# A change to a kernel

A Trainium2 kernel in raw Bass. Each change is traced through the code before it is run; then its result is given, and at the end why.

## The inputs

From the reference program:

~~~python
D_MODEL = 2048
BATCH = 1
SEQ = 256
DEPTH = 1
HEAD_DIM = 128
N_Q_HEADS = 8
N_KV_HEADS = 2
GQA_GROUP = N_Q_HEADS // N_KV_HEADS
ATTN_WIDTH = N_Q_HEADS * HEAD_DIM
KV_WIDTH = N_KV_HEADS * HEAD_DIM
WINDOW = 128
BLOCK = 128
SPAN = BLOCK + 2 * WINDOW
N_BUCKETS = 32
MAX_DISTANCE = 128
POOL_SIZES = (2, 4, 8, 16)
N_POOL_GROUPS = len(POOL_SIZES)
POOL_WIDTH = D_MODEL // 2
POOL_GROUP_WIDTH = POOL_WIDTH // N_POOL_GROUPS
SPLIT_WIDTHS = (ATTN_WIDTH, KV_WIDTH, KV_WIDTH, ATTN_WIDTH, POOL_WIDTH, POOL_WIDTH)
SPLIT_POINTS = tuple(int(s) for s in np.cumsum(SPLIT_WIDTHS)[:-1])
IN_WIDTH = int(sum(SPLIT_WIDTHS))
N_BRANCHES = 2
EPS = 1e-6
NEG_INF = -1e30
HEAD_DIM_A = 64
HQ_A = 16
HKV_A = 4
GQA_GROUP_2 = HQ_A // HKV_A
ROPE_THETA = 10000.0
H_B = 4
DK_B = D_MODEL // 2 // H_B
DV_B = D_MODEL // H_B
GK_RANK = 16
GK_NORMALIZER = 16.0
CHUNK = 64
D_FF = ((8 * D_MODEL // 3 + 255) // 256) * 256
CONV_WIDTH = 3
Q_A = HQ_A * HEAD_DIM_A
KV_A = HKV_A * HEAD_DIM_A
def setup_inputs(seed=0):
    out = dict(first_inputs(seed))
    for name, value in second_inputs(seed + 1).items():
        if name != "x":
            out[name + "_2"] = value
    return out
def setup_inputs(seed=0):
    import zlib
    import numpy as np
    out = dict(_drawn_inputs(seed))
    spreads = {}
    factors = {'rel_bias_table': 8.0,
     'pre_norm_g': 8.0,
     'post_norm_g': 8.0,
     'attn_sink': 8.0,
     'pool_scale': 8.0,
     'w_branch_attn': 4.642,
     'b_merge': 8.0,
     'mix_norm_pre_2': 5.105,
     'mix_norm_post_2': 8.0,
     'attn_sinks_2': 64.0,
     'b_gk_2': 4.331,
     'gla_norm_2': 8.0,
     'ffn_norm_pre_2': 21.434,
     'ffn_norm_post_2': 34.958,
     'conv_b_2': 21.545}
    for name, (base, spread) in spreads.items():
        noise = np.random.default_rng([zlib.crc32(name.encode()), seed]).standard_normal(out[name].shape)
        drawn = base * np.exp(spread * noise) if base else spread * noise
        out[name] = jnp.asarray(drawn.astype(out[name].dtype))
    for name, factor in factors.items():
        out[name] = (out[name] * factor).astype(out[name].dtype)
    return out
~~~

## The kernel

This version passes the check below. Parts that the changes do not touch are left out, as marked.

~~~python
from contextlib import ExitStack
import numpy as np
import concourse.bass as bass
from concourse import mybir
F32 = mybir.dt.float32
F32R = mybir.dt.float32r
I32 = mybir.dt.int32
ALU = mybir.AluOpType
ACT = mybir.ActivationFunctionType
AX = mybir.AxisListType
P = 128
T = 256
D = 2048
# ... lines 14 to 19 stand in the diff
HEADS1, KV1 = 8, 2
HEADS2, KV2, HD2 = 16, 4, 64
GH, DK, DV, CH = 4, 256, 512, 64
NC = T // CH
FF = 5632
FT = FF // P
POOLS = (2, 4, 8, 16)
PADW = 8
LINE = 512
def t5_bucket(rel):
    half, exact = 16, 8
# ... lines 31 to 67 left out
class Group:
    def __init__(self, w, col, step, slabs, operand, evac, tiles=QUAD, chunks=QUAD, bank0=0, **kw):
        self.w, self.col, self.step, self.slabs, self.operand, self.evac = w, col, step, slabs, operand, evac
        self.tiles, self.chunks, self.bank0, self.kw = tiles, chunks, bank0, kw
        self.cols = tiles * P
        self.size = chunks * self.cols
class Segment:
    def __init__(self, name, bodies, groups, hooks=None, late=None, mod=None, pre=(), post=()):
        self.name, self.bodies, self.groups, self.hooks, self.late = name, bodies, groups, hooks or {}, late or {}
        self.mod, self.pre, self.post = mod, pre, post
        self.slabs = sum(g.slabs for g in groups)
        self.tiles = sum(g.tiles for g in groups)
        self.list = [(g, s) for g in groups for s in range(g.slabs)]
def build(nc, A, out):
    ctx = ExitStack()
    with ctx:
        base = nc.sbuf_base + (-nc.sbuf_base) % 64
        KB = 1024
# ... lines 86 to 93 left out
        WST = at("w_stage", [P, 4, SLAB], F32, take(32 * KB))
# ... lines 95 to 100 left out
        PROJ = at("proj", [P, 60, T], F32, o_proj)
# ... lines 102 to 104 left out
        MST = at("mod_stage", [P, 2, D // 2], F32, o_mod)
# ... lines 106 to 117 left out
        COL = at("columns", [P, 680], F32, take(2720))
        MODV = at("mod_cols", [P, 9 * KT], F32, take(576))
        AFF = at("affine_cols", [P, 3 * KT], F32, take(192))
# ... lines 121 to 134 left out
        X = [psum(f"extra{m}") for m in range(4)]
        names = {}
        def sem(name):
            if name not in names:
                names[name] = ctx.enter_context(nc.semaphore(name))
            return names[name]
        resid = nc.dram_tensor("resid", [KT, P, T], F32, kind="Internal").ap()
# ... lines 142 to 149 left out
        col, packs, at_row, at_col = {}, [[]], 0, 0
# ... lines 151 to 160 left out
        NP = len(packs)
        pack_rows = [sum(n for _, _, n in p) for p in packs]
        ROWS = proj_tile("vector_rows", [P, NP, P], F32, 40)
        XTOK = proj_tile("x_tokens", [P, 2, D], F32, 0)
        XT0 = 16
        OHOT = proj_tile("onehot", [33, LINE], F32, 48)
        TABX = proj_tile("table_ext", [33, HEADS1], F32, 50)
        TABB = proj_tile("table_wide", [33, P], F32, 51)
        LINEB = proj_tile("line_rows", [P, 2, LINE], F32, 52)
        def vec_src(name):
            if name.startswith("conv_w") and name != "conv_w_2":
                return A["conv_w_2"][0, int(name[-1]), :].rearrange("(t p) -> t p", p=P)
            a = A[name]
            return a[0].rearrange("(t p) -> t p", p=P)
        w_in, w_merge = A["w_in"][0], A["w_merge"][0]
        w_in2 = A["w_in_2"][0]
        gp = lambda c, w=w_in, s=512, tile=None: Group(w, c, s, 4, "main", "proj", tile=c // P if tile is None else tile)
        attn_hooks = lambda o, a: {o + s: [(f"attn{s + 1}", a)] for s in range(4)}
        attn_late = lambda o, a: {o + 3: [("attn5", a)]}
        segs = []
# ... lines 181 to 185 left out
        segs[-1].groups[0].kw["tile_step"] = 12
        segs.append(Segment("gate_p1", 1, [gp(4096)], mod=(2, 2, 14), post=[("mod_end", 2), ("silu1", 0), ("v1", 0)]))
        for kv in range(2):
            arg = dict(blk=1, kv=kv, first=4 * kv)
            segs.append(Segment(f"merge{kv}", 4, [Group(w_merge, 2048 * kv, 512, 4, "main", "gate", bias=col["b_merge"] + 16 * kv,
                                                        slot=16 * kv)],
                                hooks=attn_hooks(0, arg), late=attn_late(0, arg), mod=(3, 2, 8 * kv), post=[("mod_end", 3)] if kv else []))
        segs.append(Segment("branch1", 4, [
            Group(A["w_branch_attn"][0], 0, 512, 2, "attn", "merge_a", n0=0),
            Group(A["w_branch_pool"][0], 0, 512, 2, "main", "merge_b", n0=0)], mod=(4, 2, 0), pre=[("poolmix", 0), ("prep_y", 1)]))
        segs.append(Segment("out1", 4, [Group(A["w_out"][0], 0, 512, 4, "main", "proj", tile=16)], mod=(4, 2, 8),
                            pre=[("prep_merged", 0)], post=[("mod_end", 4), ("resid", 0)]))
# ... lines 198 to 221 stand in the diff
                behind.update({0: [("conv", (1, -1, first))], 1: [("hid", (1, -1, first))]})
            segs.append(Segment(name, n, [Group(A["w_up_2"][0], 512 * first, 512, 4, "main", "ffn"),
                                          Group(A["w_up_2"][0], FF + 512 * first, 512, 4, "main", "ffn")], hooks=behind,
                                pre=[] if first else [("prep_h", 2)], post=[("last_hid", 0)] if first else []))
        for name, n, first in (("down", 3, 0), ("down_last", 1, 3)):
            segs.append(Segment(name, n, [Group(A["w_down_2"][0], P * (4 * first + j), 512, 4, "hid", "late", tiles=1,
                                                chunks=11, bank0=j, tile=4 * first + j) for j in range(4)],
                                post=[("resid", 2)] if first else []))
        s0 = t0 = m0 = g0 = n0 = b0 = 0
        for sg in segs:
# ... lines 232 to 239 left out
            n0 += sum(g.evac == "merge_b" for g in sg.groups) * sg.bodies
            assert sg.slabs % 4 == 0
        SLABS = s0
        MOD0_ROWS = 32
        mod_w = [(A["w_ada"][0], p) for p in range(3)] + [(A["w_mod_2"][0], p) for p in range(6)]
# ... lines 245 to 258 stand in the diff
            rows = sg.mod[1] if sg.mod else 0
            return {s: [r for r in range(rows) if r * sg.slabs // rows == s] for s in range(sg.slabs)} if rows else {}
        def repeat(eng, n, body):
            if n == 1:
                body(0)
            else:
                with eng.Fori(0, n) as i:
                    body(i)
        def positive(eng, s, value):
            if isinstance(value, int):
                if value > 0:
                    eng.wait_ge(s, value)
            else:
                eng.wait_ge(s, value)
        w_landed = [sem(f"slab_landed{s}") for s in range(4)]
        m_landed = [sem(f"mod_landed{s}") for s in range(2)]
        hi_made, lo_made, slab_used = sem("hi_made"), sem("lo_made"), sem("slab_used")
        bank_done, low_ready, evac_done = sem("bank_done"), sem("low_ready"), sem("evac_done")
        mod0_rows, mod_rows = sem("mod0_rows"), sem("mod_rows")
        macc_zero, mod_summed, modv_ready = sem("macc_zero"), sem("mod_summed"), sem("modv_ready")
        op_ready = sem("operand_ready")
        op_count = {}
        total = 0
        for name in ("prep_h0", "prep_y1", "prep_merged0", "prep_h1", "prep_y2", "prep_merged1", "prep_h2"):
            total += {"prep_y1": 2}.get(name, 4)
            op_count[name] = total
        seg_op = {"u0": ("prep_h0", 4), "branch1": ("prep_y1", 2), "out1": ("prep_merged0", 4), "gk": ("prep_h1", 4),
# ... lines 286 to 292 stand in the diff
        rden, probs_ready, pt_ready, pt_copied = sem("rden"), sem("probs_ready"), sem("pt_ready"), sem("pt_copied")
        av_ready, y_evac, y_hi, y_done = sem("av_ready"), sem("y_evac"), sem("y_hi"), sem("y_done")
        VTOK = proj_tile("v_tokens", [P, 2, T], F32, 10)
        KD = proj_tile("k_both_halves", [P, KV2, T], F32, 52)
        KB_ = proj_tile("k_head", [P, T], F32, 56)
        VS = proj_tile("v_head", [P, 2, HD2], F32, 57)
# ... lines 299 to 302 left out
        bias_cols = sem("bias_cols")
# ... lines 304 to 310 left out
        PU = proj_tile("pool_in", [P, 2, UPW], F32, 48)
# ... lines 312 to 335 left out
        ST = proj_tile("gla_state", [P, 2, DV], F32, 52)
# ... lines 337 to 343 stand in the diff
        xt_bank, xt_copied = sem("xt_bank"), sem("xt_copied")
        vec_t, vec_copied, c_ready = sem("vec_transposed"), sem("vec_copied"), sem("c_ready")
        line_col, line_mm, line_copied = sem("line_col"), sem("line_mm"), sem("line_copied")
        sq_ready, sq_used, sum_ready, x3_read, rs_ready = sem("sq_ready"), sem("sq_used"), sem("sum_ready"), sem("x3_read"), sem("rs_ready")
        scaled, affine, op_hi = sem("scaled"), sem("affine"), sem("operand_hi")
        r_scaled, new_x = sem("resid_scaled"), sem("new_x")
        pool_ready, pool_mixed, pool_out = sem("pool_ready"), sem("pool_mixed"), sem("pool_out")
        sg_made, sg_used, v_t, v_copied = sem("sigmoid_made"), sem("silu_made"), sem("v_transposed"), sem("v_copied")
        z_ready, z_copied, lnz, gcum = sem("z_ready"), sem("z_copied"), sem("lnz"), sem("gcum")
        sin_arg, sin_made, swapped, roped, k_dup = sem("sin_arg"), sem("sin_made"), sem("swapped"), sem("roped"), sem("k_dup")
        conv_in, conv_mid, conv_out = sem("conv_in"), sem("conv_mid"), sem("conv_out")
        conv_sig, ffn_gated, hid_val, hid_hi, hid_done = sem("conv_sig"), sem("ffn_gated"), sem("hid_val"), sem("hid_hi"), sem("hid_done")
        out_t, out_copied = sem("out_transposed"), sem("out_copied")
# ... lines 357 to 363 stand in the diff
            return g.kw["tile"] + m + i * g.kw.get("tile_step", QUAD)
# ... lines 365 to 377 left out
        def _(sp):
            def mod0(p, i, j):
                w, part = mod_w[p]
                n = 16 * p + 4 * i + j if isinstance(i, int) else i * 4 + (16 * p + j)
                if not isinstance(n, int) or n >= 4:
                    sp.wait_ge(mod0_rows, n - 3)
                src = w.rearrange("(c q) n -> c q n", q=P)[bass.ds(i * 4 + j, 1), :, part * D:(part + 1) * D]
                sp.dma_start(WST[:, j, :], src.squeeze(0)).then_inc(w_landed[j], 16)
            for j in range(4):
                mod0(0, 0, j)
            with sp.Fori(1, 4) as i:
                for j in range(4):
                    mod0(0, i, j)
# ... lines 391 to 420 stand in the diff
            nc.gpsimd.memset(SM[:, :], EPS).then_inc(const_set, 1)
            nc.gpsimd.memset(TABX[:, :], NEG).then_inc(line_set, 1)
            nc.gpsimd.memset(ROWS[:, :, :], 0.0).then_inc(vec_set, 1)
            nc.gpsimd.memset(MACC[:, :], 0.0).then_inc(macc_zero, 1)
            pool.dma_start(IDENT[:, :], A["k_ident"]).then_inc(start["const_in"], 16)
            pool.dma_start(SINK[:, 0:HEADS1], A["attn_sink"][0].partition_broadcast(P)).then_inc(start["const_in"], 16)
            pool.dma_start(SINK[:, HEADS1:], A["attn_sinks_2"][0].partition_broadcast(P)).then_inc(start["const_in"], 16)
            pool.dma_start(OHOT[:, :], A["k_onehot"]).then_inc(start["line_in"], 16)
            pool.wait_ge(line_set, 1)
            pool.dma_start(TABX[0:32, :], A["rel_bias_table"]).then_inc(start["line_in"], 16)
            pool.wait_ge(xt_copied, 8)
# ... lines 432 to 446 left out
            def stage(what, k):
                if what == "mod_end" and k < 8:
                    zero_acc(k)
                if what == "gla_gate":
                    pool.wait_ge(merge_tiles, 16)
                    pool.wait_ge(new_x, 4)
                    pool.dma_start(WGK[:, :], A["w_gk_up_2"][0]).then_inc(start["gk_in"], 16)
                    pool.dma_start(SCANM[:, :], A["k_scanmask"][0].partition_broadcast(P)).then_inc(start["gk_in"], 16)
                if what == "rope":
                    pool.wait_ge(gcum, 8)
                    pool.dma_start(PERM[:, :], A["k_perm"]).then_inc(start["rope_in"], 16)
                    pool.dma_start(INVF[:, :], A["k_invfreq"]).then_inc(start["rope_in"], 16)
                    pool.dma_start(POSI[:, :], A["positions_2"][0].partition_broadcast(P)).then_inc(start["rope_in"], 16)
                    pool.dma_start(BIAS[:, :, :].rearrange("q b n -> q (b n)"), A["k_mask2"]).then_inc(start["mask_in"], 16)
                if what == "resid":
                    if k < 2:
                        for j in range(4):
                            pool.wait_ge(new_x, 4 * k + j + 1)
                            pool.dma_start(resid[4 * j:4 * j + 4].rearrange("t q n -> q t n"),
                                           PROJ[:, 32 + 4 * j:36 + 4 * j, :]).then_inc(start["resid_stored"], 16)
# ... lines 467 to 482 left out
            for sg in segs:
# ... lines 484 to 488 left out
                    def body(i, sg=sg):
                        arg = sg.hooks[0][0][1]
                        u = unit(arg, i)
                        pool.wait_ge(start["lines_stored"], 16 * HEADS1)
                        pool.wait_ge(biased, u)
                        for b in range(2):
                            first = 255 - P * b
                            line = lines[bass.ds(u, 1), first:first + P * (LINE - 1)].squeeze(0)
                            pool.dma_start(BIAS[:, b, :], line.rearrange("(q k) -> q k", k=LINE - 1)[:, 0:T])\
                                .then_inc(bias_landed, 16)
                        store_gate(sg, sg.groups[0], i, 0)
# ... lines 500 to 508 left out
                    def body(i, sg=sg):
                        if sg.name == "gates2":
                            pool.wait_ge(gs["y"], i * 4)
                            pool.dma_start(OG[:, :, :], gates[1, bass.ds(i * 4 + 32, 4)].rearrange("t q n -> q t n"))\
                                .then_inc(gs["og_in"], 16)
                        for e, g in enumerate(sg.groups):
                            pool.wait_ge(evac_done, sg.tile0 + 4 * (e + 1) + i * sg.tiles)
                            slot = g.kw["slot"] + i * g.kw.get("slot_step", 4)
                            pool.dma_start(gates[1, bass.ds(slot, 4)].rearrange("t q n -> q t n"), GST[1][:, :, :])\
                                .then_inc(gate_stored, 16)
# ... lines 519 to 523 left out
                if sg.name in ("branch1", "branch2"):
# ... lines 525 to 529 left out
                    def body(i):
                        for n0_ in range(per):
                            n = i * per + n0_
                            pool.wait_ge(merge_tiles, (n + 4 * blk) * 4)
                            for half in range(2):
                                pool.dma_start(GL[:, half, :, :],
                                               gates[blk, bass.ds(n * 4 + 16 * half, 4)].rearrange("t q n -> q t n"))\
                                    .then_inc(gates_in, 16)
# ... lines 538 to 543 left out
        def _(act):
# ... lines 545 to 548 left out
                act.wait_ge(chain["act"], links[0])
            def activate(o, i_, f, **kw):
# ... lines 551 to 569 stand in the diff
                    return
                s1 = s + 1
                act.wait_ge(w_landed[s1 % 4], landed(sg, i, s1))
                g1 = sg.slab0 + s1 + i * sg.slabs
                positive(act, slab_used, g1 - 1)
                activate(WH[:, s1 % 2, 0:size], WST[:, s1 % 4, 0:size], ACT.Copy).then_inc(hi_made, 1)
            def evac_low(sg, i, g, e, m, t):
                if m == g.tiles - 1:
                    act.wait_ge(slab_used, sg.slab0 + sum(x.slabs for x in sg.groups[:e + 1]) + i * sg.slabs)
                else:
                    act.wait_ge(bank_done, sg.bank_base + sum(x.tiles - 1 for x in sg.groups[:e]) + m + 1 + i * sg.banks)
# ... lines 581 to 587 left out
            def norm(k, ready, src, src0):
# ... lines 589 to 598 left out
            def stage(what, k, sg):
# ... lines 600 to 651 left out
                if what == "v1" or what == "rope":
                    blk = 1 if what == "v1" else 2
# ... lines 654 to 669 left out
            def hook(name, arg, i):
                if name == "attn1":
                    u = unit(arg, i)
                    positive(act, scores_ready, u)
                    take_wait(30)
                    if arg["blk"] == 1:
                        q = PROJ[:, bass.ds(i + arg["first"], 1), :].squeeze(1)
# ... lines 677 to 687 stand in the diff
                    act.wait_ge(conv_out, b * 8 + 4)
                    activate(SG[:, :, :], CV[:, :, :], ACT.Sigmoid).then_inc(conv_sig, 1)
                if name == "hid":
# ... lines 691 to 693 left out
                    activate(HID[:, bass.ds(b * 4, 4), 0:T], CV[:, :, :], ACT.Copy).then_inc(hid_hi, 1)
                if name == "attn2":
# ... lines 696 to 698 left out
                    for a in range(nh):
                        for b in range(2):
# ... lines 701 to 707 stand in the diff
                if name == "attn4":
                    u = unit(arg, i)
                    act.wait_ge(pt_ready, u + 1)
                    positive(act, av_ready, u)
                    for a in range(n_heads(arg)):
                        ins = activate(PTS[:, a, :, :], X[2 + a][:, :].rearrange("q (b n) -> q b n", b=2), ACT.Copy)
                    ins.then_inc(pt_copied, 1)
# ... lines 715 to 740 left out
                if name == "gla7":
# ... lines 742 to 744 left out
                    activate(VF[:, :, :], PROJ[:, bass.ds(h * 4 + 28, 4), :], ACT.Square).then_inc(gs["sq"], 1)
                if name == "gla8":
                    h = i
                    act.wait_ge(gs["sum"], h + 1)
                    activate(RSH[:, :], X[0][:, 0:T], ACT.Sqrt, bias=EPSC, scale=1.0 / DV).then_inc(gs["rt"], 1)
                if name == "gla8":
                    h = i
# ... lines 752 to 758 stand in the diff
            for n, sg in enumerate(segs):
                for what, k in sg.pre:
                    stage(what, k, sg)
                def body(i):
                    s = 0
                    t = sg.tile0 + i * sg.tiles
                    for e, g in enumerate(sg.groups):
                        for q in range(g.slabs):
                            split_hi(sg, i, n, s)
                            for h in sg.hooks.get(s, ()):
                                hook(*h, i)
                            s += 1
                        if g.evac == "merge_a":
                            mg = sg.merge0 + g.kw["n0"] + i * (len(sg.groups) // 2)
                            act.wait_ge(gates_in, mg * 32 + 32)
                            activate(GL[:, :, :, :], GL[:, :, :, :], ACT.Sigmoid).then_inc(sig_ready, 1)
                        if "bias" in g.kw:
                            activate(BM[:, :], COL[:, bass.ds(i * 4 + g.kw["bias"], 4)], ACT.Copy).then_inc(bias_cols, 1)
                            act.wait_ge(bias_cols, i + (g.kw["slot"] // 4 + 1))
                        for m in range(g.tiles):
                            evac_low(sg, i, g, e, m, t + m)
                        t = t + g.tiles
                        for h in sg.late.get(s - 1, ()):
                            hook(*h, i)
# ... lines 783 to 786 left out
        def _(dve):
            links = [0]
            def link(ins):
                links[0] += 1
# ... lines 791 to 816 stand in the diff
                stt(MACC[:, :], WST[:, j, :], CSI[:, bass.ds(i * 4 + j, 1)], MACC[:, :], ALU.mult, ALU.add)\
                    .then_inc(mod0_rows, 1)
            def stage_mod_end(part):
                dve.wait_ge(mod_summed, part + 1)
                tt(MODV[:, part * KT:(part + 1) * KT], X[3][:, 0:KT], COL[:, mod_b[part]:mod_b[part] + KT], ALU.add)\
                    .then_inc(modv_ready, 1)
            dve.wait_ge(macc_zero, 1)
            dve.wait_ge(c_ready, 2)
# ... lines 825 to 831 left out
            def mod_row(sg, i, r):
                part, rows, first = sg.mod
                dve.wait_ge(macc_zero, part + 1)
                c = part_csi(part) + first + r
                for half in range(2):
                    n2 = sg.mod0 + 2 * r + half + i * (2 * rows)
# ... lines 838 to 989 left out
            def hook(name, arg, i):
# ... lines 991 to 1019 left out
                if name == "attn2":
# ... lines 1021 to 1025 left out
                    else:
                        dve.wait_ge(start["mask_in"], 16)
# ... lines 1028 to 1030 left out
                    dve.wait_ge(biased, u + 1)
                    nc.vector.tensor_reduce(MX[:, 0:2 * nh], SC[:, 0:nh, :, :].rearrange("q a b n -> q (a b) n"), AX.X,
# ... lines 1033 to 1039 stand in the diff
                if name == "attn3":
                    u = unit(arg, i)
# ... lines 1042 to 1052 left out
                if name == "attn5":
                    u = unit(arg, i)
                    dve.wait_ge(av_ready, u + 1)
                    if arg["blk"] == 1:
                        dve.wait_ge(sg_used, 1)
                        tt(YT[:, :], X[0][:, 0:T], PROJ[:, bass.ds(i + (12 + arg["first"]), 1), :].squeeze(1), ALU.mult)\
                            .then_inc(y_evac, 1)
# ... lines 1060 to 1066 stand in the diff
                v4 = lambda ap: ap.rearrange("q d (c n) -> q d c n", c=NC)
                if name == "gla0":
                    h = i
                    b = v4(PROJ[:, bass.ds(h * 2 + GB, 2), :])
                    positive(dve, gs["st"], h * 3)
# ... lines 1072 to 1171 left out
            for n, sg in enumerate(segs):
# ... lines 1173 to 1178 left out
                if sg.name == "up_first":
                    dve.wait_ge(start["resid_stored"], 128)
                    dve.wait_ge(op_ready, op_count["prep_h2"])
# ... lines 1182 to 1188 stand in the diff
                    t = sg.tile0 + i * sg.tiles
# ... lines 1190 to 1199 stand in the diff
                        t = t + g.tiles
                        for h in sg.late.get(s - 1, ()):
                            hook(*h, i)
                repeat(dve, sg.bodies, body)
                for what, k in sg.post:
                    stage(what, k, sg)
        @block.tensor
        def _(pe):
# ... lines 1208 to 1215 stand in the diff
            pe.wait_ge(start["x_in"], 16)
            pe.wait_ge(vec_copied, NP)
            for b in range(8):
                if b >= 4:
                    pe.wait_ge(xt_copied, b - 3)
# ... lines 1221 to 1223 left out
                ins.then_inc(xt_bank, 1)
            pe.wait_ge(xt_copied, 8)
            for h in range(HEADS1):
                pe.wait_ge(line_col, h + 1)
                if h >= 2:
                    pe.wait_ge(line_copied, h - 1)
                mm(X[h % 2][:, :], TABB[:, :], OHOT[:, :], start=True, stop=True).then_inc(line_mm, 1)
            pe.wait_ge(line_copied, HEADS1)
            def mod_end(part):
                if part < 2:
                    pe.wait_ge(mod0_rows, 16 * (part + 1))
# ... lines 1235 to 1242 stand in the diff
                for t in range(KT):
                    ins = mm(X[3][:, t:t + 1], MACC[:, t * P:(t + 1) * P], ONES[:, 0:1], start=True, stop=True)
                ins.then_inc(mod_summed, 1)
            def norm(k):
                positive(pe, x3_read, k)
# ... lines 1248 to 1254 left out
                ins.then_inc(sum_ready, 1)
            def stage(what, k, sg):
# ... lines 1257 to 1263 stand in the diff
                    for b in range(8):
                        half, c = b // 4, b % 4
# ... lines 1266 to 1281 left out
                if what in ("v1", "rope"):
                    blk = 1 if what == "v1" else 2
# ... lines 1284 to 1310 left out
            def hook(name, arg, i):
                if name == "attn1":
# ... lines 1313 to 1315 left out
                    for a in range(n_heads(arg)):
                        for b in range(2):
                            if arg["blk"] == 1:
                                q, k = QB[:, b * P:(b + 1) * P], PROJ[:, 8 + arg["kv"], :]
                            else:
                                q, k = QB[64 * a:64 * a + 64, b * P:(b + 1) * P], KB_[64 * a:64 * a + 64, :]
                            ins = mm(X[a][:, b * T:(b + 1) * T], q, k, start=True, stop=True)
                    ins.then_inc(scores_ready, 1)
                if name == "attn3":
                    u = unit(arg, i)
# ... lines 1326 to 1331 stand in the diff
                                ins = nc.tensor.transpose(X[2 + a][:, kb * T + b * P:kb * T + (b + 1) * P],
                                                          SC[:, a, b, kb * P:(kb + 1) * P], IDENT[:, :])
                    ins.then_inc(pt_ready, 1)
                if name == "attn4":
                    u = unit(arg, i)
                    pe.wait_ge(pt_copied, u + 1)
                    pe.wait_ge(v_copied, arg["blk"])
# ... lines 1339 to 1396 left out
                if name == "gla7":
                    h = i
                    pe.wait_ge(gs["sq"], h + 1)
# ... lines 1400 to 1408 stand in the diff
                if sg.name == "gates2":
                    pe.wait_ge(y_evac, 16)
                    pe.wait_ge(pt_copied, 16)
                    pe.wait_ge(modv_ready, 7)
                def body(i):
# ... lines 1414 to 1466 left out
    arrays, A = {}, {}
    for name, a in given.items():
        arrays[f"in_{name}"] = a
        A[name] = nc.dram_tensor(f"in_{name}", a.shape, mybir.dt.from_np(a.dtype), kind="ExternalInput").ap()
# ... lines 1471 to 1474 left out
~~~

## The check

Each version is built for the chip and then run in the instruction-level simulator with its race detector on. The run must end, and the outputs must be finite and agree with the reference within bounds. A version can fail by a data race, a semaphore race, a deadlock, NaN or inf, wrong values, a read of memory that it has not written, or a refusal by the build. The simulator fills memory that was never written with NaN and refuses most reads of bytes that still belong to an earlier tile. The race detector takes semaphore waits and drains, with what follows from them, as order. Queue order serves between TensorE's matmuls and transposes, except in the row-tile case below; on another engine it does not order a compute instruction's write after an earlier compute instruction's read, whatever the distance. It also counts as data races, when nothing orders them, two engines on one PSUM bank and 32-partition quadrant, reads included; two matmuls from different row tiles of one tiling mode into one bank and quadrant; and two Pool instructions in which different Q7 cores both read or both write the same 16 partitions, the cores being counted from each operand's start partition. A wait on an engine's compute instruction covers its earlier compute instructions. Most reads of SBUF or PSUM bytes last written under another tensor's name are refused, padding included.

## Change 1, to the kernel above

~~~diff
--- before.py
+++ after.py
@@ -14,6 +14,7 @@
 KT = D // P
 QUAD = 4
 SLAB = 2048
+LEAD = 3
 EPS = 1e-6
 NEG = -1e30
 W1 = 1024
@@ -198,24 +199,25 @@
         g2 = lambda c, t: Group(w_in2, c, 512, 4, "main", "proj", tile=t)
         segs.append(Segment("gk", 1, [Group(w_in2, 5632, 0, 4, "main", "proj", tiles=1, bank0=3, tile=59)],
                             pre=[("prep_h", 1)], post=[("gla_gate", 0)]))
-        segs.append(Segment("qkv2", 3, [g2(0, 0)], mod=(5, 4, 0), post=[("rope", 0)]))
-        segs.append(Segment("qkvb", 4, [Group(w_in2, 1536, 1024, 4, "main", "proj", tile=12, tile_step=8),
-                                        Group(w_in2, 2048, 1024, 4, "main", "proj", tile=16, tile_step=8)],
-                            hooks={**attn_hooks(0, dict(blk=2, half=0)), **attn_hooks(4, dict(blk=2, half=1))},
-                            late={**attn_late(0, dict(blk=2, half=0)), **attn_late(4, dict(blk=2, half=1))},
-                            mod=(5, 1, 12), post=[("mod_end", 5)]))
+        segs.append(Segment("qkv2", 3, [g2(0, 0)], mod=(5, 2, 0), post=[("rope", 0)]))
+        for name, kv0, mod in (("qkvb_a", 0, (5, 5, 6)), ("qkvb_b", 2, (6, 4, 0))):
+            pair = [dict(blk=2, kv=kv0, pair=2 * kv0 + half) for half in range(2)]
+            segs.append(Segment(name, 2, [Group(w_in2, 1536 + 1024 * kv0, 1024, 4, "main", "proj", tile=12 + 8 * kv0, tile_step=8),
+                                          Group(w_in2, 2048 + 1024 * kv0, 1024, 4, "main", "proj", tile=16 + 8 * kv0, tile_step=8)],
+                                hooks={**attn_hooks(0, pair[0]), **attn_hooks(4, pair[1])},
+                                late={**attn_late(0, pair[0]), **attn_late(4, pair[1])},
+                                mod=mod, post=[] if kv0 else [("mod_end", 5)]))
         segs.append(Segment("og", 4, [Group(w_in2, 5648, 512, 4, "main", "gate", slot=32)],
-                            mod=(6, 4, 0), post=[("mod_end", 6)]))
+                            mod=(6, 2, 8), post=[("mod_end", 6)]))
         segs.append(Segment("gates2", 4, [Group(w_in2, 7696, 1024, 4, "main", "gate", slot=0, slot_step=8),
                                           Group(w_in2, 8208, 1024, 4, "main", "gate", slot=4, slot_step=8)],
                             hooks={s: [(f"gla{s}", None)] for s in range(8)},
                             late={3: [("gla3d", None)], 7: [("gla8", None)]}, mod=(7, 4, 0), post=[("mod_end", 7)]))
         fa = lambda n: Group(A["w_branch_attn_2"][0], 512 * n, 1024, 2, "attn", "merge_a", n0=n)
         fb = lambda n: Group(A["w_branch_gla_2"][0], 512 * n, 1024, 4, "main", "merge_b", n0=n)
-        segs.append(Segment("branch2", 2, [fa(0), fb(0), fa(1), fb(1)], mod=(8, 8, 0), pre=[("prep_y", 2)],
-                            post=[("mod_end", 8)]))
-        segs.append(Segment("out2", 4, [Group(A["w_out_2"][0], 0, 512, 4, "main", "proj", tile=16)],
-                            pre=[("prep_merged", 1)], post=[("resid", 1)]))
+        segs.append(Segment("branch2", 2, [fa(0), fb(0), fa(1), fb(1)], mod=(8, 6, 0), pre=[("prep_y", 2)]))
+        segs.append(Segment("out2", 4, [Group(A["w_out_2"][0], 0, 512, 4, "main", "proj", tile=16)], mod=(8, 1, 12),
+                            pre=[("prep_merged", 1)], post=[("mod_end", 8), ("resid", 1)]))
         for name, n, first in (("up_first", 1, 0), ("up", 10, 1)):
             behind = {4: [("conv", (0, 0, first))], 5: [("gate", (0, 0, first))]}
             if first:
@@ -245,14 +247,7 @@
         mod_b = [col["b_ada"] + 16 * p for p in range(3)] + [col["b_mod_2"] + 16 * p for p in range(6)]
         def part_csi(part):
             return 0 if part < 3 else KT
-        x3 = {("mod", 0): 0, ("mod", 1): 1, ("norm", 0): 2}
         norm_of = {("prep_h", 0): 0, ("resid", 0): 1, ("prep_h", 1): 2, ("resid", 1): 3, ("prep_h", 2): 4, ("resid", 2): 5}
-        for sg in segs:
-            for what, k in list(sg.pre) + list(sg.post):
-                if what == "mod_end":
-                    x3[("mod", k)] = len(x3)
-                elif (what, k) in norm_of:
-                    x3[("norm", norm_of[(what, k)])] = len(x3)
         def landed(sg, i, s):
             return 16 * (MOD0_ROWS // 4 + sg.slab0 // 4 + s // 4 + 1) + i * (16 * (sg.slabs // 4))
         def mods_behind(sg):
@@ -286,7 +281,7 @@
                   "branch2": ("prep_y2", 4), "out2": ("prep_merged1", 4), "up_first": ("prep_h2", 4)}
         n_heads = lambda arg: 1 if arg["blk"] == 1 else 2
         def unit(arg, i):
-            return i + arg["first"] if arg["blk"] == 1 else i * 2 + (8 + arg["half"])
+            return i + arg["first"] if arg["blk"] == 1 else i * 2 + (8 + arg["pair"])
         scale_of = {1: 128 ** -0.5, 2: HD2 ** -0.5}
         bias_landed, q_staged, scores_ready = sem("bias_landed"), sem("q_staged"), sem("scores_ready")
         biased, row_max, neg_max, exps, expsum = sem("biased"), sem("row_max"), sem("neg_max"), sem("exps"), sem("expsum")
@@ -337,7 +332,7 @@
         OG = proj_tile("gla_out_gate", [P, 4, T], F32, 56)
         TRI = at("tri", [P, CH], I32, o_bias)
         OT = proj_tile("out_rows", [P, 2, D], F32, 0)
-        start = {k: sem(k) for k in ("x_in", "vec_in", "const_in", "line_in", "pool_in", "gk_in", "rope_in", "mask_in", "tri_in",
+        start = {k: sem(k) for k in ("x_in", "vec0_in", "vec_in", "const_in", "line_in", "pool_in", "gk_in", "rope_in", "mask_in", "tri_in",
                                      "x_t_stored", "lines_stored", "resid_stored", "resid_in", "out_stored")}
         chain = {k: sem(k + "_chain") for k in ("act", "dve", "pe")}
         const_set, line_set, vec_set = sem("const_set"), sem("line_set"), sem("vec_set")
@@ -357,7 +352,6 @@
         gs = {k: sem("gla_" + k) for k in ("og_in", "vf", "vt", "vb", "diff", "exps", "qe", "ke", "dec", "qin", "diff2", "exp2", "ks",
                                            "kt", "ktok", "at", "atm", "o", "su", "st", "oev", "sq", "sum", "rt", "rs",
                                            "sig", "gate", "n1", "n2", "y")}
-        after_norm = {0: "prep_h0", 1: None}
         def tiles_done(sg, i, m=0):
             return sg.tile0 + m + 1 + i * sg.tiles
         def tile_of(g, i, m):
@@ -391,30 +385,44 @@
             with sp.Fori(0, 4) as i:
                 for j in range(4):
                     mod0(1, i, j)
-            for sg in segs:
+            def load_slab(sg, i, di, s):
+                g, q = sg.list[s]
+                n = sg.slab0 + s + di * sg.slabs + i * sg.slabs
+                if isinstance(n, int) and n < 4:
+                    sp.wait_ge(mod0_rows, 29 + n)
+                else:
+                    sp.wait_ge(lo_made, n - 3)
+                src = g.w.rearrange("(c q) n -> q c n", q=P)[:, q * g.chunks:(q + 1) * g.chunks,
+                                                             bass.ds(i * g.step + (di * g.step + g.col), g.cols)]
+                sp.dma_start(WST[:, s % 4, 0:g.size].rearrange("q (c n) -> q c n", c=g.chunks), src)\
+                    .then_inc(w_landed[s % 4], 16)
+            def load_mod_row(sg, i, r):
+                part, rows, first = sg.mod
+                w, sub = mod_w[part]
+                n2 = sg.mod0 + 2 * r + i * (2 * rows)
+                for half in range(2):
+                    positive(sp, mod_rows, n2 + (half - 1))
+                    c0 = sub * D + half * (D // 2)
+                    src = w.rearrange("(c q) n -> c q n", q=P)[bass.ds(i * rows + (first + r), 1), :, c0:c0 + D // 2]
+                    sp.dma_start(MST[:, half, :], src.squeeze(0)).then_inc(m_landed[half], 16)
+            for s in range(LEAD):
+                load_slab(segs[0], 0, 0, s)
+            for n, sg in enumerate(segs):
                 behind = mods_behind(sg)
-                def body(i):
-                    for s, (g, q) in enumerate(sg.list):
-                        n = sg.slab0 + s + i * sg.slabs
-                        if isinstance(n, int) and n < 4:
-                            sp.wait_ge(mod0_rows, 29 + n)
-                        else:
-                            sp.wait_ge(lo_made, n - 3)
-                        src = g.w.rearrange("(c q) n -> q c n", q=P)[:, q * g.chunks:(q + 1) * g.chunks,
-                                                                     bass.ds(i * g.step + g.col, g.cols)]
-                        sp.dma_start(WST[:, s % 4, 0:g.size].rearrange("q (c n) -> q c n", c=g.chunks), src)\
-                            .then_inc(w_landed[s % 4], 16)
+                def body(i, last=False):
+                    for s in range(sg.slabs):
+                        s3 = s + LEAD
+                        if s3 < sg.slabs:
+                            load_slab(sg, i, 0, s3)
+                        elif not last:
+                            load_slab(sg, i, 1, s3 - sg.slabs)
+                        elif n + 1 < len(segs):
+                            load_slab(segs[n + 1], 0, 0, s3 - sg.slabs)
                         for r in behind.get(s, ()):
-                            part, rows, first = sg.mod
-                            w, sub = mod_w[part]
-                            n2 = sg.mod0 + 2 * r + i * (2 * rows)
-                            for half in range(2):
-                                positive(sp, mod_rows, n2 + (half - 1))
-                                c0 = sub * D + half * (D // 2)
-                                src = w.rearrange("(c q) n -> c q n", q=P)[bass.ds(i * rows + (first + r), 1), :,
-                                                                           c0:c0 + D // 2]
-                                sp.dma_start(MST[:, half, :], src.squeeze(0)).then_inc(m_landed[half], 16)
-                repeat(sp, sg.bodies, body)
+                            load_mod_row(sg, i, r)
+                if sg.bodies > 1:
+                    repeat(sp, sg.bodies - 1, body)
+                body(sg.bodies - 1, last=True)
         @block.gpsimd
         def _(pool):
             nc.gpsimd.memset(ONES[:, :], 1.0).then_inc(const_set, 1)
@@ -551,19 +559,31 @@
                 return nc.scalar.activation(o, i_, f, **kw)
             def take_wait(c):
                 activate(SM[:, c:c + 1], EPSC, ACT.Copy)
-            act.dma_start(XTOK[:, :, :], A["x"][0].rearrange("(b q) n -> q b n", q=P)).then_inc(start["x_in"], 16)
             act.wait_ge(vec_set, 1)
             for n, pack in enumerate(packs):
                 for name, r0, rows in pack:
-                    act.dma_start(ROWS[r0:r0 + rows, n, :], vec_src(name)).then_inc(start["vec_in"], 16)
-            act.wait_ge(vec_copied, 1)
-            activate(AFF[:, 0:2 * KT], COL[:, 0:2 * KT], ACT.Sigmoid).then_inc(c_ready, 1)
+                    act.dma_start(ROWS[r0:r0 + rows, n, :], vec_src(name)).then_inc(start["vec_in" if n else "vec0_in"], 16)
+                if n == 0:
+                    act.dma_start(XTOK[:, :, :], A["x"][0].rearrange("(b q) n -> q b n", q=P)).then_inc(start["x_in"], 16)
+            for n in range(NP):
+                c0 = sum(pack_rows[:n])
+                act.wait_ge(vec_t, n + 1)
+                activate(COL[:, c0:c0 + pack_rows[n]], X[n % 2][:, 0:pack_rows[n]], ACT.Copy).then_inc(vec_copied, 1)
+                if n == 0:
+                    act.wait_ge(vec_copied, 1)
+                    activate(AFF[:, 0:2 * KT], COL[:, 0:2 * KT], ACT.Sigmoid).then_inc(c_ready, 1)
             for b in range(8):
-                if b % 2:
-                    act.wait_ge(xt_bank, b + 1)
-                    act.wait_ge(xt_copied, b)
-                    activate(PROJ[:, XT0 + 2 * b:XT0 + 2 * b + 2, :], X[b % 4][:, :].rearrange("q (t n) -> q t n", t=2),
-                             ACT.Copy).then_inc(xt_copied, 1)
+                act.wait_ge(xt_bank, b + 1)
+                activate(PROJ[:, XT0 + 2 * b:XT0 + 2 * b + 2, :], X[b % 4][:, :].rearrange("q (t n) -> q t n", t=2),
+                         ACT.Copy).then_inc(xt_copied, 1)
+            act.wait_ge(start["line_in"], 32)
+            for h in range(HEADS1):
+                positive(act, line_mm, h)
+                activate(TABB[:, :], TABX[:, h:h + 1].broadcast_to([33, P]), ACT.Copy).then_inc(line_col, 1)
+                act.wait_ge(line_mm, h + 1)
+                if h >= 2:
+                    act.wait_ge(start["lines_stored"], 16 * h)
+                activate(LINEB[:, h % 2, :], X[h % 2][:, :], ACT.Copy).then_inc(line_copied, 1)
             def split_hi(sg, i, n, s):
                 size = ahead(n, s)
                 if not size:
@@ -677,11 +697,11 @@
                     else:
                         act.wait_ge(k_dup, 8)
                         act.wait_ge(v_copied, 2)
-                        q = PROJ[:, bass.ds(i * 2 + arg["half"], 1), :].squeeze(1)
-                        activate(KB_[:, :], KD[:, bass.ds(i, 1), :].squeeze(1), ACT.Copy)
+                        q = PROJ[:, bass.ds(i * 2 + arg["pair"], 1), :].squeeze(1)
+                        activate(KB_[:, :], KD[:, bass.ds(i + arg["kv"], 1), :].squeeze(1), ACT.Copy)
                         positive(act, av_ready, u)
                         take_wait(36)
-                        activate(VS[:, :, :], VTOK[:, :, bass.ds(i * HD2, HD2)], ACT.Copy)
+                        activate(VS[:, :, :], VTOK[:, :, bass.ds(i * HD2 + HD2 * arg["kv"], HD2)], ACT.Copy)
                     activate(QB[:, :], q, ACT.Copy, scale=scale_of[arg["blk"]]).then_inc(q_staged, 1)
                 if name == "gate":
                     b = i + (arg[1] + arg[2])
@@ -701,7 +721,7 @@
                             c = 2 * a + b
                             activate(SC[:, a, b, :], SC[:, a, b, :], ACT.Exp, bias=NEGM[:, c:c + 1],
                                      accum_out=ROWSUM[:, c:c + 1])
-                        s0_ = i + arg["first"] if arg["blk"] == 1 else i * 4 + (HEADS1 + 2 * arg["half"] + a)
+                        s0_ = i + arg["first"] if arg["blk"] == 1 else i * 4 + (HEADS1 + 2 * arg["pair"] + a)
                         ins = activate(ESINK[:, 2 * a:2 * a + 2], NEGM[:, 2 * a:2 * a + 2], ACT.Exp,
                                        bias=SINK[:, bass.ds(s0_, 1)])
                     ins.then_inc(exps, 1)
@@ -752,7 +772,7 @@
                     act.wait_ge(gs["og_in"], h * 16 + 16)
                     activate(VF[:, :, :], OG[:, :, :], ACT.Sigmoid).then_inc(gs["sig"], 1)
             def unit_tile(arg, i):
-                return i + arg["first"] if arg["blk"] == 1 else i * 2 + arg["half"]
+                return i + arg["first"] if arg["blk"] == 1 else i * 2 + arg["pair"]
             stage("prep_h", 0, segs[0])
             act.wait_ge(w_landed[0], 16 * (MOD0_ROWS // 4 + 1))
             activate(WH[:, 0, :], WST[:, 0, :], ACT.Copy).then_inc(hi_made, 1)
@@ -791,26 +811,8 @@
                 ins.then_inc(chain["dve"], 1)
                 dve.wait_ge(chain["dve"], links[0])
             tt, ts, stt = nc.vector.tensor_tensor, nc.vector.tensor_scalar, nc.vector.scalar_tensor_tensor
-            for n in range(NP):
-                c0 = sum(pack_rows[:n])
-                dve.wait_ge(vec_t, n + 1)
-                nc.vector.tensor_copy(COL[:, c0:c0 + pack_rows[n]], X[n % 2][:, 0:pack_rows[n]]).then_inc(vec_copied, 1)
             dve.wait_ge(c_ready, 1)
             tt(CSI[:, :], COL[:, 0:2 * KT], AFF[:, 0:2 * KT], ALU.mult).then_inc(c_ready, 1)
-            for b in range(8):
-                if b % 2 == 0:
-                    dve.wait_ge(xt_bank, b + 1)
-                    positive(dve, xt_copied, b)
-                    nc.vector.tensor_copy(PROJ[:, XT0 + 2 * b:XT0 + 2 * b + 2, :],
-                                          X[b % 4][:, :].rearrange("q (t n) -> q t n", t=2)).then_inc(xt_copied, 1)
-            dve.wait_ge(start["line_in"], 32)
-            for h in range(HEADS1):
-                positive(dve, line_mm, h)
-                nc.vector.tensor_copy(TABB[:, :], TABX[:, h:h + 1].broadcast_to([33, P])).then_inc(line_col, 1)
-                dve.wait_ge(line_mm, h + 1)
-                if h >= 2:
-                    dve.wait_ge(start["lines_stored"], 16 * h)
-                nc.vector.tensor_copy(LINEB[:, h % 2, :], X[h % 2][:, :]).then_inc(line_copied, 1)
             def mod0(p, i, j):
                 dve.wait_ge(w_landed[j], 16 * (4 * p + 1) + i * 16)
                 positive(dve, mod0_rows, 16 * p + j + i * 4)
@@ -1033,7 +1035,7 @@
                                             ALU.max).then_inc(row_max, 1)
                     dve.wait_ge(row_max, u + 1)
                     for a in range(nh):
-                        s0_ = i + arg["first"] if arg["blk"] == 1 else i * 4 + (HEADS1 + 2 * arg["half"] + a)
+                        s0_ = i + arg["first"] if arg["blk"] == 1 else i * 4 + (HEADS1 + 2 * arg["pair"] + a)
                         ins = ts(NEGM[:, 2 * a:2 * a + 2], MX[:, 2 * a:2 * a + 2], SINK[:, bass.ds(s0_, 1)], -1.0,
                                  ALU.max, ALU.mult)
                     ins.then_inc(neg_max, 1)
@@ -1060,7 +1062,7 @@
                         c = i + arg["first"]
                     else:
                         nc.vector.tensor_copy(YT[:, :], X[0][:, 0:T]).then_inc(y_evac, 1)
-                        c = i * 2 + arg["half"]
+                        c = i * 2 + arg["pair"]
                     dve.wait_ge(y_hi, u + 1)
                     tt(OPA[:, bass.ds(c, 1), T:2 * T], YT[:, :].unsqueeze(1), OPA[:, bass.ds(c, 1), 0:T].bitcast(F32),
                        ALU.subtract).then_inc(y_done, 1)
@@ -1182,7 +1184,7 @@
                     nc.vector.memset(UP[:, :, 0:2], 0.0)
                 if sg.name == "u0":
                     dve.wait_ge(start["x_t_stored"], 16)
-                if sg.name == "qkvb":
+                if sg.name == "qkvb_a":
                     dve.wait_ge(start["resid_stored"], 64)
                 def body(i):
                     s = 0
@@ -1190,10 +1192,10 @@
                     for e, g in enumerate(sg.groups):
                         for q in range(g.slabs):
                             split_lo(sg, i, n, s)
+                            for h in sg.hooks.get(s, ()):
+                                hook(*h, i)
                             for r in behind.get(s, ()):
                                 mod_row(sg, i, r)
-                            for h in sg.hooks.get(s, ()):
-                                hook(*h, i)
                             s += 1
                         for m in range(g.tiles):
                             evac(sg, i, g, e, m, t + m)
@@ -1208,8 +1210,11 @@
             mm = nc.tensor.matmul
             pe.wait_ge(start["const_in"], 48)
             pe.wait_ge(const_set, 2)
-            pe.wait_ge(start["vec_in"], 16 * sum(len(p) for p in packs))
             for n in range(NP):
+                if n:
+                    pe.wait_ge(start["vec_in"], 16 * sum(len(p) for p in packs[1:]))
+                else:
+                    pe.wait_ge(start["vec0_in"], 16 * len(packs[0]))
                 if n >= 2:
                     pe.wait_ge(vec_copied, n - 1)
                 nc.tensor.transpose(X[n % 2][:, 0:P], ROWS[:, n, :], IDENT[:, :]).then_inc(vec_t, 1)
@@ -1235,8 +1240,10 @@
                 else:
                     pe.wait_ge(mod_rows, 32 * (part - 1))
                 positive(pe, modv_ready, part)
-                positive(pe, x3_read, (0, 0, 1, 1, 1, 3, 3, 3, 3)[part])
+                pe.wait_ge(x3_read, (1, 1, 1, 1, 1, 3, 3, 3, 3)[part])
                 if part == 5:
+                    pe.wait_ge(pt_copied, 12)
+                if part == 6:
                     pe.wait_ge(pt_copied, 16)
                 if part == 7:
                     pe.wait_ge(gs["oev"], 4)
@@ -1257,7 +1264,7 @@
                 if what == "mod_end":
                     mod_end(k)
                 if what in ("prep_h", "resid"):
-                    pe.wait_ge(modv_ready, {("prep_h", 0): 2, ("resid", 0): 5, ("prep_h", 1): 5, ("resid", 1): 9,
+                    positive(pe, modv_ready, {("prep_h", 0): 0, ("resid", 0): 5, ("prep_h", 1): 5, ("resid", 1): 9,
                                             ("prep_h", 2): 9, ("resid", 2): 9}[(what, k)])
                     norm(norm_of[(what, k)])
                 if what == "resid" and k == 2:
@@ -1326,6 +1333,8 @@
                     pe.wait_ge(probs_ready, u + 1)
                     pe.wait_ge(v_copied, arg["blk"])
                     positive(pe, pt_copied, u)
+                    if arg["blk"] == 2 and arg["kv"]:
+                        pe.wait_ge(modv_ready, 6)
                     for a in range(n_heads(arg)):
                         for kb in range(2):
                             for b in range(2):
@@ -1400,9 +1409,9 @@
                     for m in range(4):
                         ins = mm(X[0][:, 0:T], ONES[:, :], VF[:, m, :], start=(m == 0), stop=(m == 3))
                     ins.then_inc(gs["sum"], 1)
+            stage("prep_h", 0, segs[0])
             mod_end(0)
             mod_end(1)
-            stage("prep_h", 0, segs[0])
             for n, sg in enumerate(segs):
                 for what, k in sg.pre:
                     stage(what, k, sg)
~~~

### Trace

1. Hunks in order.
- LEAD = 3 is a new constant.
- qkvb is split into qkvb_a and qkvb_b with two bodies each. The mod rows of parts 5, 6 and 8 are redistributed, and mod_end 8 moves to out2.
- The dicts `x3` and `after_norm` go. `unit` and the other indices use `pair`.
- A semaphore vec0_in is added.
- SP loads each slab three slabs early into WST and peels its last body.
- Act takes over the COL, XT and line copies (X banks 0 to 3, TABB, LINEB), and DVE loses them.
- Act's q, KB_, VS and SINK indices change, as do DVE's SINK and OPA indices.
- DVE runs hooks before mod rows.
- PE has new vec waits, new x3_read, pt_copied and modv_ready waits, and norm 0 comes before mod_end 0 and 1.

2. Mod row totals; each part needs 16 rows. Part 5: qkv2 3*2 = 6, then qkvb_a 2*5 = 10 from first = 6, total 16. Part 6: qkvb_b 2*4 = 8, og 4*2 = 8 from 8, total 16. Part 8: branch2 2*6 = 12, out2 4*1 = 4 from 12, total 16. `pe.wait_ge(mod_rows, 32 * (part - 1))` is 128 for part 5 and 224 for part 8, which matches 32 halves per part from part 2 on.

3. Attention indices. kv0 = 2, i = 1, half = 1 gives pair = 5, unit = 2 + 8 + 5 = 15. Formerly i = 3, half = 1 gave 6 + 9 = 15. q tile is 2 + 5 = 7, KD index 3, VTOK offset 64 + 128 = 192, sink 4 + 8 + 10 + a = 22 + a; formerly 12 + 8 + 2 + a = 22 + a. Weight column 1536 + 2048 + 1024 = 4608 = 1536 + 3*1024; tile 12 + 16 + 8 = 36 = 12 + 24. All agree. An unprinted use of `arg["half"]` cannot be seen.

4. SP lead. Initially slabs 0, 1 and 2 wait mod0_rows 29, 30, 31. Does slab 3 still wait 32? That holds if segment u0 has one body: i = 0 is a plain int, s3 = 3, n = 3, wait 32. With a register i the int test would fail, as it would in the earlier `body(i)`; u0's body count is not printed. Slab 4 waits lo_made 1, so slot 0 is free. Middle, qkvb_a (8 slabs): s = 5 gives s3 = 8, hence load_slab(sg, i, 1, 0), with n = slab0 + 8 + i*8, column i*1024 + 1024 + col. In the peeled body s = 5 loads slab 0 of the next segment, with n = that slab0. Slots use s % 4, and slab counts are multiples of 4, so w_landed order and counts are as `landed` expects. The final body of the last segment stops at its own slabs.

5. Can the lead lock SP against DVE? At step G, SP waits lo_made G before it loads slab G + 3 and then row G. DVE runs split_lo one slab ahead, so lo_made G is reached around iteration G - 2, before mod_row at G needs its data. The row load waits only earlier mod_rows. No cycle.

6. Act's startup copies. PE transposes pack 0 after vec0_in = 16*len(packs[0]); later packs wait all of vec_in. ROWS' memset is ordered by Act's vec_set wait before its DMAs. Act copies X[n % 2] after vec_t n + 1, and PE waits vec_copied n - 1 for n >= 2. The sigmoid waits vec_copied 1, at which time only pack 0's increment can exist. DVE's CSI waits c_ready 1, which covers the COL copy in front of it. DVE's later read of COL at mod_b follows mod_summed, from PE, which waited `vec_copied, NP`.

7. XT and line copies. PE waits xt_copied b - 3 for b >= 4; Act alone now makes the eight increments in order. Act's copy reads X[b % 4] after xt_bank b + 1. Lines: Act writes TABB after line_mm h, PE reads it after line_col h + 1, Act reads X[h % 2] after line_mm h + 1, PE reuses that bank after line_copied h - 1. LINEB's reuse waits lines_stored 16*h, issued in lines not printed and keyed as before. A [33, P] step-0 SBUF input with an SBUF output, and PSUM reads, are ordinary for ScalarE. ScalarE copies fp32 through, so values hold.

8. Norm 0 before mod_end 0. X[3]: PE's norm sums, Act reads them, and mod_end 0 waits `x3_read, 1`. Would that lock? If DVE made the x3_read increment after its own stage_mod_end(0), yes. Act's norm is declared as the consumer helper, and the printed `gla8` pattern has Act take the Sqrt straight from PSUM; the actual increment is in lines left out. If Act makes it, norm 0 needs only Act and PE, and DVE can finish mod0 meanwhile. Pool's zero_acc follows mod_summed, with no way back.

9. Does dropping PE's modv_ready 2 before norm 0 lose an order? Formerly every reader of sum_ready for k = 0 also followed the MODV writes. The affine step reads MODV and rewrites AFF, which CSI read. Its waits stand in omitted lines; whether it names modv_ready or links by itself is not shown. Queue order on VectorE would not suffice: the Trainium skill's VectorE page says a same-engine read after write needs a semaphore. This stays as the main doubt, not a demonstrated failure.

10. X[3] around the split. mod_end 5 waits pt_copied 12: qkvb_a's units are 8 to 11, so all four copies out of X[3] are done. It then writes X[3], DVE reads it and raises modv_ready to 6. In qkvb_b, attn3 has `pe.wait_ge(modv_ready, 6)` when kv is 2, before the X[3] transposes; attn1 touches X[0] and X[1]. mod_end 6 waits pt_copied 16 after og. Closed both ways.

11. MACC. Part 6 rows in qkvb_b wait macc_zero 7: the initial increment plus zero_acc 0 to 5. zero_acc(5) comes at qkvb_a's post on Pool, after PE's mod_end 5. That needs Act's attn4 for unit 11, all inside qkvb_a. No cycle. mod_end 8 precedes resid 1 in out2's post on every engine, and resid 1 waits modv_ready 9, so norm 3's write of X[3] follows DVE's read.

12. x3_read table: parts 2 to 4 follow norm 0 (1); 5 to 8 follow norms 0, 1, 2 (3). Norm 3 comes after part 8. Consistent.

13. DVE hooks before mod rows. mod_row touches MST, MACC and CSI; hooks touch attention and GLA buffers. Each hook carries its own printed waits (row_max, biased, av_ready). An order that a hook drew only from a preceding mod_row wait would be lost, but slabs without rows already ran hooks that way: qkvb had one row in eight slabs.

14. Weighing. All printed counts, slots and banks close. The riskiest new access is X[3] by mod_end 5 in mid-attention, closed by `pe.wait_ge(pt_copied, 12)` and the modv_ready 6 wait in attn3. What remains is the moved norm 0, with its MODV order in unseen lines: a data race would be the likeliest failure. The forecast is a pass.

Verdict before the run: it passes the check (chance of passing: 66 in 100).

### Result

The version passed the check.

## Why change 1 passed

A near version failed with a semaphore race:

~~~text
SemaphoreRace: Activation (I-2129) waits for semaphore $152 lines_stored >= 16, which can be met by Pool (I-1774) (incremented it to 16) and also by Pool (I-1776) (incremented it to 32): on hardware the wait may pass after either.
~~~

From that version to this one:

~~~diff
--- before.py
+++ after.py
@@ -353,5 +353,4 @@
                                            "kt", "ktok", "at", "atm", "o", "su", "st", "oev", "sq", "sum", "rt", "rs",
                                            "sig", "gate", "n1", "n2", "y")}
-        after_norm = {0: "prep_h0", 1: None}
         def tiles_done(sg, i, m=0):
             return sg.tile0 + m + 1 + i * sg.tiles
@@ -584,5 +583,5 @@
                 act.wait_ge(line_mm, h + 1)
                 if h >= 2:
-                    act.wait_ge(start["lines_stored"], 16 * (h - 1))
+                    act.wait_ge(start["lines_stored"], 16 * h)
                 activate(LINEB[:, h % 2, :], X[h % 2][:, :], ACT.Copy).then_inc(line_copied, 1)
             def split_hi(sg, i, n, s):
~~~

The place most easily broken is LINEB's reuse, now on Act. Row h goes into `LINEB[:, h % 2, :]`, so it must follow the store of row h-2. The guard is `act.wait_ge(start["lines_stored"], 16 * h)`.

All row stores add 16 to the one semaphore `lines_stored`. Before Act's copy h only rows 0 to h-1 exist, so at most h stores can have been issued (taking each store to follow its row's copy; the storing lines are not printed). The largest possible value is then 16*h, and the wait is met only when every one has landed: 32 at h = 2, 112 at h = 7.

The near version waited `16 * (h - 1)`, which is 16 at h = 2 with two stores possibly in flight. Its message names that case: `lines_stored >= 16` can be met by Pool I-1774 or by I-1776. Row 1's store could therefore release the overwrite of row 0's slot. The removed `after_norm` plays no part in the message.

The deciding rule is behind the message: among DMA increments that the waiter does not yet know to have landed, as with these stores, one that a wait does not count must be ordered after the wait or after the increments that it counts. The Trainium skill's DMA page supports it: two DMAs in flight on one semaphore can pass a wait before the earlier has landed. In the kernel before, DVE held the same `16 * h` wait. The simulator pass settles nothing about the chip.

The trace in hindsight. The forecast was right. Step 13 overstates: "Each hook carries its own printed waits" is not so, since DVE's lines for `attn3` and most of the GLA hooks are left out. Step 7 reached the critical line, "LINEB's reuse waits lines_stored 16*h", but did not ask why it is 16*h rather than the 16*(h-1) that the slot alone suggests. Step 14 ranked X[3] as the riskiest access instead; its waits, `pt_copied, 12` and `modv_ready, 6`, do close it in step 10.

Steps 5, 7, 8, 9 and 11 rest partly on left-out lines: `split_lo`, the row stores, the x3_read increment, the affine step's waits and `zero_acc`. The pass settles, for the simulator, step 8's doubt about a deadlock and step 9's about MODV order.

To carry over. When a copy loop over a two-slot buffer is moved to another engine and its DMA stores share one semaphore, check that each wait equals the total of all stores that can have been issued by then, not only the count that the reused slot needs, unless the stores it leaves out are ordered after those it counts.
